# Mixer input projection: V of the windowed branch written block-interleaved at the store, and the default Strassen product order used for this projection

A Trainium2 kernel in Tile, reviewed for correctness before it was run.

## The reference

~~~python
import jax, jax.numpy as jnp
from jax import lax
import numpy as np
D_MODEL = 1024
BATCH = 1
SEQ = 1024
DEPTH = 1
HEAD_DIM = 64
NA_HEADS = 8
NB_HEADS = 8
NB_KV_HEADS = 2
GRID_W = 64
NA_KH_MAX = 8
NA_KW = 16
WIN = 128
BLOCK = 128
ROPE_THETA = 10000.0
D_FF = 2816
EPS = 1e-6
WIDTH_A = NA_HEADS * HEAD_DIM
WIDTH_BQ = NB_HEADS * HEAD_DIM
WIDTH_BKV = NB_KV_HEADS * HEAD_DIM
D_IN = 3 * WIDTH_A + WIDTH_BQ + 2 * WIDTH_BKV + 2 * D_MODEL
SPLITS = (WIDTH_A, 2 * WIDTH_A, 3 * WIDTH_A,
          3 * WIDTH_A + WIDTH_BQ,
          3 * WIDTH_A + WIDTH_BQ + WIDTH_BKV,
          3 * WIDTH_A + WIDTH_BQ + 2 * WIDTH_BKV,
          3 * WIDTH_A + WIDTH_BQ + 2 * WIDTH_BKV + D_MODEL)
kernel_name = "hybrid_natten_swa_gated_macaron"
def rms_norm(x, g):
    xf = x.astype(jnp.float32)
    y = xf * lax.rsqrt(jnp.mean(xf * xf, axis=-1, keepdims=True) + EPS)
    return (y * g.astype(jnp.float32)).astype(x.dtype)
def swiglu(x, w_gate, w_up, w_down):
    return (jax.nn.silu(x @ w_gate) * (x @ w_up)) @ w_down
def rope(x, pos):
    half = x.shape[-1] // 2
    inv = ROPE_THETA ** (-jnp.arange(half, dtype=jnp.float32) / half)
    ang = pos.astype(jnp.float32)[:, None] * inv[None, :]
    cos = jnp.cos(ang)[None, :, None, :]
    sin = jnp.sin(ang)[None, :, None, :]
    x1 = x[..., :half].astype(jnp.float32)
    x2 = x[..., half:].astype(jnp.float32)
    out = jnp.concatenate([x1 * cos - x2 * sin, x2 * cos + x1 * sin], axis=-1)
    return out.astype(x.dtype)
def neighbourhood_attention_2d(q, k, v, rpb):
    B, T, H, dh = q.shape
    rows = T // GRID_W
    kh = min(NA_KH_MAX, rows)
    q = q.reshape(B, rows, GRID_W, H, dh)
    k = k.reshape(B, rows, GRID_W, H, dh)
    v = v.reshape(B, rows, GRID_W, H, dh)
    cols = jnp.arange(GRID_W)
    col_start = jnp.clip(cols - NA_KW // 2, 0, GRID_W - NA_KW)
    col_idx = col_start[:, None] + jnp.arange(NA_KW)[None, :]
    col_off = col_idx - cols[:, None] + (NA_KW - 1)
    rpb = rpb.astype(jnp.float32)
    scale = dh ** -0.5
    def row_block(args):
        r, q_r = args
        rs = jnp.clip(r - kh // 2, 0, rows - kh)
        k_slab = lax.dynamic_slice_in_dim(k, rs, kh, axis=1)
        v_slab = lax.dynamic_slice_in_dim(v, rs, kh, axis=1)
        k_g = k_slab[:, :, col_idx]
        v_g = v_slab[:, :, col_idx]
        row_off = rs + jnp.arange(kh) - r + (NA_KH_MAX - 1)
        bias = rpb[:, row_off[None, :, None], col_off[:, None, :]]
        s = jnp.einsum('bchd,bicjhd->bhcij', q_r, k_g).astype(jnp.float32) * scale
        s = s + bias[None]
        p = jax.nn.softmax(s.reshape(B, H, GRID_W, kh * NA_KW), axis=-1)
        p = p.reshape(B, H, GRID_W, kh, NA_KW).astype(v.dtype)
        return jnp.einsum('bhcij,bicjhd->bchd', p, v_g)
    out = lax.map(row_block, (jnp.arange(rows), jnp.moveaxis(q, 1, 0)))
    return jnp.moveaxis(out, 0, 1).reshape(B, T, H * dh)
def windowed_gqa_sink(q, k, v, sink):
    B, T, Hq, dh = q.shape
    Hkv = k.shape[2]
    G = Hq // Hkv
    nb = T // BLOCK
    qb = q.reshape(B, nb, BLOCK, Hkv, G, dh)
    def band(a):
        ap = jnp.pad(a, ((0, 0), (BLOCK, BLOCK), (0, 0), (0, 0)))
        ab = ap.reshape(B, nb + 2, BLOCK, Hkv, dh)
        return jnp.concatenate([ab[:, :-2], ab[:, 1:-1], ab[:, 2:]], axis=2)
    kb = band(k)
    vb = band(v)
    qpos = jnp.arange(nb)[:, None] * BLOCK + jnp.arange(BLOCK)[None, :]
    kpos = jnp.arange(nb)[:, None] * BLOCK - BLOCK + jnp.arange(3 * BLOCK)[None, :]
    kp = kpos[:, None, :]
    mask = (jnp.abs(qpos[:, :, None] - kp) <= WIN) & (kp >= 0) & (kp < T)
    s = jnp.einsum('bnqhgd,bnkhd->bnhgqk', qb, kb).astype(jnp.float32) * (dh ** -0.5)
    s = jnp.where(mask[None, :, None, None], s, -jnp.inf)
    sink_l = sink.astype(jnp.float32).reshape(Hkv, G)[None, None, :, :, None, None]
    m = jnp.maximum(jnp.max(s, axis=-1, keepdims=True), sink_l)
    e = jnp.exp(s - m)
    p = e / (jnp.sum(e, axis=-1, keepdims=True) + jnp.exp(sink_l - m))
    o = jnp.einsum('bnhgqk,bnkhd->bnqhgd', p.astype(v.dtype), vb)
    return o.reshape(B, T, Hq * dh)
def setup_inputs(seed: int = 0) -> dict:
    key = jax.random.key(seed)
    ks = jax.random.split(key, 20)
    f32 = jnp.float32
    def w(k, shape, fan_in):
        return jax.random.normal(k, shape, f32) * (fan_in ** -0.5)
    def gain(k, shape):
        return 1.0 + 0.02 * jax.random.normal(k, shape, f32)
    return {
        "x": jax.random.normal(ks[0], (BATCH, SEQ, D_MODEL), f32),
        "ffn1_norm": gain(ks[1], (DEPTH, D_MODEL)),
        "ffn1_w_gate": w(ks[2], (DEPTH, D_MODEL, D_FF), D_MODEL),
        "ffn1_w_up": w(ks[3], (DEPTH, D_MODEL, D_FF), D_MODEL),
        "ffn1_w_down": w(ks[4], (DEPTH, D_FF, D_MODEL), D_FF),
        "mix_norm": gain(ks[5], (DEPTH, D_MODEL)),
        "w_in": w(ks[6], (DEPTH, D_MODEL, D_IN), D_MODEL),
        "na_rpb": 0.1 * jax.random.normal(ks[7], (DEPTH, NA_HEADS, 2 * NA_KH_MAX - 1, 2 * NA_KW - 1), f32),
        "sink_logit": 0.5 * jax.random.normal(ks[8], (DEPTH, NB_HEADS), f32),
        "w_branch_a": w(ks[9], (DEPTH, WIDTH_A, D_MODEL), WIDTH_A),
        "w_branch_b": w(ks[10], (DEPTH, WIDTH_BQ, D_MODEL), WIDTH_BQ),
        "w_out": w(ks[11], (DEPTH, D_MODEL, D_MODEL), D_MODEL),
        "ffn2_norm": gain(ks[12], (DEPTH, D_MODEL)),
        "ffn2_w_gate": w(ks[13], (DEPTH, D_MODEL, D_FF), D_MODEL),
        "ffn2_w_up": w(ks[14], (DEPTH, D_MODEL, D_FF), D_MODEL),
        "ffn2_w_down": w(ks[15], (DEPTH, D_FF, D_MODEL), D_FF),
        "final_norm": gain(ks[16], (D_MODEL,)),
    }
def reference(x, ffn1_norm, ffn1_w_gate, ffn1_w_up, ffn1_w_down, mix_norm, w_in, na_rpb,
              sink_logit, w_branch_a, w_branch_b, w_out, ffn2_norm, ffn2_w_gate, ffn2_w_up,
              ffn2_w_down, final_norm):
    B, T, _ = x.shape
    pos = jnp.arange(T)
    h = x
    for l in range(DEPTH):
        h = h + 0.5 * swiglu(rms_norm(h, ffn1_norm[l]), ffn1_w_gate[l], ffn1_w_up[l], ffn1_w_down[l])
        u = rms_norm(h, mix_norm[l])
        z = u @ w_in[l]
        qa, ka, va, qb, kb, vb, ga, gb = jnp.split(z, SPLITS, axis=-1)
        qa = qa.reshape(B, T, NA_HEADS, HEAD_DIM)
        ka = ka.reshape(B, T, NA_HEADS, HEAD_DIM)
        va = va.reshape(B, T, NA_HEADS, HEAD_DIM)
        ya = neighbourhood_attention_2d(qa, ka, va, na_rpb[l])
        qb = rope(qb.reshape(B, T, NB_HEADS, HEAD_DIM), pos)
        kb = rope(kb.reshape(B, T, NB_KV_HEADS, HEAD_DIM), pos)
        vb = vb.reshape(B, T, NB_KV_HEADS, HEAD_DIM)
        yb = windowed_gqa_sink(qb, kb, vb, sink_logit[l])
        merged = jax.nn.sigmoid(ga) * (ya @ w_branch_a[l]) + jax.nn.sigmoid(gb) * (yb @ w_branch_b[l])
        h = h + merged @ w_out[l]
        h = h + 0.5 * swiglu(rms_norm(h, ffn2_norm[l]), ffn2_w_gate[l], ffn2_w_up[l], ffn2_w_down[l])
    return rms_norm(h, final_norm)
_drawn_inputs = setup_inputs
def setup_inputs(seed=0):
    import zlib
    import numpy as np
    out = dict(_drawn_inputs(seed))
    spreads = {}
    factors = {'ffn1_norm': 6.131,
     'mix_norm': 8.0,
     'na_rpb': 7.705,
     'sink_logit': 8.0,
     'ffn2_norm': 7.302,
     'final_norm': 2.86}
    for name, (base, spread) in spreads.items():
        noise = np.random.default_rng([zlib.crc32(name.encode()), seed]).standard_normal(out[name].shape)
        drawn = base * np.exp(spread * noise) if base else spread * noise
        out[name] = __import__('jax').numpy.asarray(drawn.astype(out[name].dtype))
    for name, factor in factors.items():
        out[name] = (out[name] * factor).astype(out[name].dtype)
    return out
~~~

## The kernel before

This version passed the check below.

Parts that the change does not touch are left out, as marked.

~~~python
from contextlib import ExitStack
import numpy as np
import concourse.bass as bass
import concourse.tile as tile
from concourse import mybir
from concourse.masks import make_identity
from concourse._compat import with_exitstack
F32 = mybir.dt.float32
F32R = mybir.dt.float32r
AF = mybir.ActivationFunctionType
ALU = mybir.AluOpType
P = 128
T = 1024
D = 1024
NC8 = D // P
NTT = T // P
FF = 2816
NF = FF // P
HD = 64
GW = 64
ROWS = T // GW
NEG = -1.0e30
BIG = 1.0e38
EPS = 1e-6
QA, KA, VA, QB, KVB, GA, GB = 0, 512, 1024, 1536, 2048, 2304, 3328
# ... lines 26 to 28 left out
def trunk_kernel(ctx, tc, x, xt, n1, wg1, wu1, wd1, nm, win, rpb, sink, wa, wb, wo,
# ... lines 30 to 33 left out
    const = ctx.enter_context(tc.tile_pool(name="const", bufs=1))
    main = ctx.enter_context(tc.tile_pool(name="main", bufs=1))
    ps = ctx.enter_context(tc.tile_pool(name="ps", bufs=4, space=bass.MemoryType.PSUM))
    dram = ctx.enter_context(tc.tile_pool(name="dram", bufs=1, space=bass.MemoryType.DRAM))
# ... lines 38 to 41 left out
    ident = const.tile([P, P], F32, name="ident")
    make_identity(nc, ident)
    nhalf4 = const.tile([P, 4], F32, name="nhalf")
# ... lines 45 to 47 left out
    fa = main.tile([P, 4096], F32, name="fa")
    fx = {}
    def new_fx(k, dt=F32):
        fx[k] = main.tile([P, 1024], dt, tag=f"fx{k}", bufs=1, name=nm_("fx"))
        return fx[k]
    def new_ar(g, dt=F32R):
        ar[g] = main.tile([P, 4, 1024], dt, tag=f"ar{g}", bufs=1, name=nm_("ar"))
# ... lines 55 to 57 left out
    def bank(tag):
        return ps.tile([P, 512], F32, tag=tag, name=nm_(tag))
    def raw4():
        return main.tile([P, 1024], F32, tag="raw", bufs=4, name=nm_("raw"))
    def xs4():
        return main.tile([P, 1024], F32, tag="xs", bufs=2, name=nm_("xs"))
    def ws4():
        return main.tile([P, 1024], F32R, tag="ws", bufs=8, name=nm_("ws"))
    def split(dst_hi, dst_lo, src, eng=None):
        nc.scalar.copy(dst_hi, src)
        (eng or nc.vector).tensor_tensor(dst_lo, src, f32v(dst_hi), op=ALU.subtract)
    def load_split(h, l, src_ap, a, b, r=None, eng=None):
        n = a * b
        r = raw4() if r is None else r
        nc.sync.dma_start(r[:, :n].rearrange("p (a b) -> p a b", a=a), src_ap)
        split(h[:, :n], l[:, :n], r[:, :n], eng)
        return (h[:, :n].rearrange("p (a b) -> p a b", a=a), l[:, :n].rearrange("p (a b) -> p a b", a=a))
    def w_cols(w, c0, n=P):
        return w[:, c0:c0 + n].rearrange("(c p) f -> p c f", p=P)
    def load_w(w, c0, r=None, eng=None):
        return load_split(ws4(), ws4(), w_cols(w, c0), w.shape[0] // P, P, r, eng)
    def load_gain(g):
        gb = const.tile([P, 1152], F32, tag="gain", bufs=1, name=nm_("gain"))
        nc.sync.dma_start(gb[:, :D], g.partition_broadcast(P))
        return gb[:, :D]
    def normed(h, gb, xs=None, parts=1):
        xs = xs4() if xs is None else xs
        w = D // parts
        cols = [slice(i * w, (i + 1) * w) for i in range(parts)]
        st = const.tile([P, 4], F32, tag="st", bufs=4, name=nm_("st"))
        for i, c in enumerate(cols):
            nc.scalar.activation(xs[:, c], h[:, c], AF.Square, scale=D ** -0.5, accum_out=st[:, i:i + 1])
        if parts == 2:
            nc.gpsimd.tensor_tensor(st[:, 0:1], st[:, 0:1], st[:, 1:2], op=ALU.add)
        nc.gpsimd.tensor_scalar(st[:, 0:1], st[:, 0:1], EPS, None, op0=ALU.add)
        nc.gpsimd.tensor_tensor(st[:, 2:3], st[:, 0:1], nhalf, op=ALU.pow)
        for c in cols:
            nc.vector.scalar_tensor_tensor(out=xs[:, c], in0=h[:, c], scalar=st[:, 2:3], in1=gb[:, c],
                                           op0=ALU.mult, op1=ALU.mult)
        return xs
    def turned(xs):
        pts = []
        for half in range(2):
            pt = bank("d")
            for c in range(4):
                nc.tensor.transpose(pt[:, c * P:(c + 1) * P], xs[:, (half * 4 + c) * P:(half * 4 + c + 1) * P], ident)
            pts.append(pt.rearrange("p (c t) -> p c t", c=4))
        return pts
    def mm3(banks, first, last, lhs, rhs, **kw):
        for b, r in zip(banks, rhs):
            nc.tensor.matmul(b, lhs[0], r[0], start=first, stop=False, **kw)
        for b, r in zip(banks, rhs):
            nc.tensor.matmul(b, lhs[0], r[1], start=False, stop=False, **kw)
        for b, r in zip(banks, rhs):
            nc.tensor.matmul(b, lhs[1], r[0], start=False, stop=last, **kw)
    def drain(gen, n=1 << 30):
        for _ in range(n):
            if next(gen, gen) is gen:
                return
    def res(t):
        return fx[t] if t < 4 else fa[:, (t - 4) * 1024:(t - 3) * 1024]
    def transition(pre, gain, turn_tile, post, halves=1, ahead=2):
        h, xs = {}, {}
        n = NTT // halves
        for base in range(0, NTT, n):
            for t in (base, base + 1):
                h[t] = pre(t)
            xs[base] = normed(h.pop(base), gain)
            yield
            for t in range(base, base + n):
# ... lines 128 to 135 left out
                yield
        post(NTT - 1)
    B11, B21, T2, T1, B22, T3, T4 = range(7)
    def rhs(o):
        return [ar[o][:, k:k + 2, :].rearrange("p a (b t) -> p (a b) t", b=2) for k in (0, 2)]
    kept = []
    def to_strassen(t, xs):
        pa, pb = turned(xs)
        tt = t % 4
        cols = slice(tt * P, (tt + 1) * P)
        def put(o, src, eng=None):
            h, l = rhs(o)
            split(h[:, :, cols], l[:, :, cols], src, eng)
        x11 = res(tt)[:, :512].rearrange("p (c t) -> p c t", c=4)
        x21 = res(tt)[:, 512:].rearrange("p (c t) -> p c t", c=4)
        if t < 4:
            put(B11, pa)
            put(B21, pb)
            nc.scalar.copy(x11, pa)
            nc.scalar.copy(x21, pb)
            return
        t1 = res(t)[:, :512].rearrange("p (c t) -> p c t", c=4)
        t2 = res(t)[:, 512:].rearrange("p (c t) -> p c t", c=4)
        nc.vector.tensor_tensor(t1, pa, x11, op=ALU.subtract)
        put(T1, t1)
        nc.vector.tensor_tensor(t2, pb, t1, op=ALU.subtract)
        put(T2, t2)
        put(B22, pb)
        nc.vector.tensor_tensor(x11, t2, x11, op=ALU.subtract)
        nc.vector.tensor_tensor(x21, x21, t2, op=ALU.subtract)
        if kept:
            x12 = main.tile([P, 512], F32, tag="s1", bufs=1, name=nm_("s1"))
            nc.scalar.copy(x12.rearrange("p (c t) -> p c t", c=4), pa)
            nc.sync.dma_start(kept[0][t - 4], x12)
    def strassen_rest():
        for o, k in ((T3, 0), (T4, 512)):
            h, l = rhs(o)
            for tt in range(4):
                cols = slice(tt * P, (tt + 1) * P)
                split(h[:, :, cols], l[:, :, cols], res(tt)[:, k:k + 512].rearrange("p (c t) -> p c t", c=4))
    NP = NF // 2
    PRODUCTS = ("P1", "P2", "P5", "P6", "P7", "P3", "P4")
    RIGHT = dict(P1=B11, P2=B21, P6=T2, P5=T1, P7=T3, P3=B22, P4=T4)
    def products(src, n, after, at_end, extra, ring, by_hand=False, order=PRODUCTS):
        seq = [(i, p, m) for i in range(n) for p in order for m in range(2)]
        early = [(i, p, m) for i in (range(2, 5) if by_hand else range(3)) for p in ("P1", "P2") for m in range(2)]
        if by_hand:
            early = [(i, p, m) for p in ("P2", "P1") for i in range(2) for m in range(2)] + early
        shared = (2, 3, 4) if by_hand else (2,)
        seq = early + [s for s in seq if s not in early]
        raws, ahead, lhs, snap, bks = {}, {}, {}, [{} for _ in range(n)], [{} for _ in range(n)]
        nraw, nsn = [0], [0]
        def raw_slot():
            r = nraw[0] % (4 + len(extra))
            nraw[0] += 1
            return res(extra[r - 4]) if r >= 4 else raw4()
        def sn(kept=False):
            if kept:
                return main.tile([P, 512], F32, tag="hs", bufs=6, name=nm_("hs"))
            k = ring[nsn[0] % len(ring)]
            nsn[0] += 1
            return res(k // 2)[:, k % 2 * 512:k % 2 * 512 + 512]
        def load(i, m, half, k=None):
            if k is not None:
                nraw[0] = k
            r = raws[i, m, half] = raw_slot()
            fetch(r, i, m, half)
        def load_ahead(i):
            for m in range(2):
                ahead[i, m] = main.tile([P, 1024], F32, tag="ws", bufs=8, name=nm_("ahead"))
                fetch(ahead[i, m], i, m, 0)
        def load_early(i, m, r, part):
            if i:
                ahead[i, m] = r
                fetch(r, i, m, 0)
            else:
                if (0, m, 0) not in raws:
                    raws[0, m, 0] = raw_slot()
                fetch(raws[0, m, 0], i, m, 0, slice(4 * part, 4 * part + 4))
        def fetch(r, i, m, half, part=slice(0, NC8)):
            nc.sync.dma_start(r.rearrange("p (c f) -> p c f", f=P)[:, part], src(i, m, half)[:, part])
        def pieces(q):
            i, p, m = seq[q]
            if i and (i, p, m) in early:
                a = ahead[i, m][:, 512 if p == "P2" else 0:][:, :512]
                todo = {}
            else:
                for half in range(1 if by_hand and (i, p, m) in early else 2):
                    if (i, m, half) not in raws:
                        load(i, m, half)
                r1, r2 = raws[i, m, 0], raws.get((i, m, 1))
                a11, a12, a21, a22 = [None if r is None else r[:, k:k + 512] for r in (r1, r2) for k in (0, 512)]
                a = dict(P1=a11, P2=a12, P6=a11, P7=a21, P3=a12, P4=a22).get(p)
                if p == "P5":
                    a = main.tile([P, 512], F32, tag="s1", bufs=1, name=nm_("s1"))
                todo = dict(P5=dict(a=(a, a21, a22, ALU.add), b=(a21, a11, a21, ALU.subtract), c=(a11, a, a11, ALU.subtract)),
                            P3=dict(a=(a12, a12, a11, ALU.subtract))).get(p, {})
            w = []
            def hi():
                w.append(ws4())
                nc.scalar.copy(w[0][:, :512], a)
            def lo():
                nc.vector.tensor_tensor(w[0][:, 512:], a, f32v(w[0][:, :512]), op=ALU.subtract)
                lhs[q] = w[0]
            def op(d, x, y, o):
                nc.vector.tensor_tensor(d, x, y, op=o)
            return {k: (lambda t=todo[k]: op(*t)) if k in todo else dict(hi=hi, lo=lo)[k]
                    for k in ("a", "hi", "lo", "b", "c") if k in todo or len(k) == 2}
        def prep(q):
            if q < len(seq):
                for f in pieces(q).values():
                    f()
        def multiply(q):
            i, p, m = seq[q]
            w = lhs.pop(q)
            h, l = rhs(RIGHT[p])
            first = p in ("P1", "P2", "P5")
            if p in ("P1", "P6", "P7", "P4"):
                if i in shared and p == "P6":
                    first = True
                if first:
                    bks[i]["W", m] = bank("d" if i in shared and p == "P1" else "g")
                b = bks[i]["W", m]
            elif p == "P2":
                if i in shared:
                    bks[i]["X", m] = bks[i]["W", m]
                    first = False
                else:
                    bks[i]["X", m] = bank("d" if i or by_hand else "g")
                b = bks[i]["X", m]
            else:
                if p == "P5":
                    bks[i]["Y", m] = bank("d")
                b = bks[i]["Y", m]
# ... lines 270 to 275 left out
        def prep_until(n):
            while done[0] < min(n, len(seq)):
                prep(done[0])
                done[0] += 1
        begun, ended, half_done = [0], [0], {}
        def finish(q):
            if q not in half_done:
                half_done[q] = after(*seq[q], bks[seq[q][0]], snap[seq[q][0]], sn)
            return half_done[q] or iter(())
        def run():
            while begun[0] < len(seq):
                q = begun[0]
                begun[0] += 1
                prep_until(q + (1 if q < 4 else 2 if q < len(early) else 6 if by_hand and seq[q][0] <= 4 else 8))
                yield from multiply(q)
                while ended[0] < begun[0]:
                    drain(finish(ended[0]))
                    at_end(len(seq) - 1 - ended[0])
                    ended[0] += 1
        def hand_over(n):
# ... lines 296 to 307 left out
    def hidden(wg, wu, at_end, ring=(8, 9, 10, 11), by_hand=False):
        shared = (2, 3, 4) if by_hand else (2,)
        rooms = {}
        def room(i, key, m, sn):
            if not by_hand or i < 2 or (i, key) == (2, "P1"):
                return sn(True)
            if (i, key) not in rooms:
                rooms[i, key] = f32v(ws4()) if i == 4 else xs4() if key == "11" else \
                    const.tile([P, 1152], F32, tag="gain", bufs=1, name=nm_("kept"))
            return rooms[i, key][:, m * 512:m * 512 + 512]
        def put(i, p, src):
            nc.gpsimd.dma_start(hid[PRODUCTS.index(p), i], src)
        def after(i, p, m, bks, snap, sn):
            p1 = snap.get(("P1", m))
            if by_hand and i < 2 and p == "P2":
# ... lines 323 to 391 left out
    def pair_slots(s):
        return slot(s), slot(s + 1)
    def load_pair(dst, src, eng=None):
        r = raw4()
        nc.sync.dma_start(r, src)
        split(dst[0], dst[1], r, eng)
    SOURCE = dict(P1="B11", P2="B21", P5="B11", P6="B11", P3="B22", P7="B12", P4="B21")
    class Down:
        ORDER = ("P2", "P1", "P5", "P6", "P3", "P7", "P4")
        def __init__(self, n, w, scale, place, left=None, dram=None, loads={}, ring=(22, 24, 26), shift=0):
            self.n, self.w, self.scale, self.place, self.left, self.dram, self.loads = n, w, scale, place, left, dram, loads
            self.seq = [(k, p) for k in self.ORDER for p in range(n)]
# ... lines 404 to 457 left out
        def prep_until(self, n):
            while self.done < min(n, len(self.seq)):
                self.prep(self.done)
                self.done += 1
        def at_end(self, n):
            if n == 10:
                self.load_blocks("B11")
# ... lines 465 to 505 left out
        def into(self, tr, prods):
# ... lines 507 to 517 left out
            drain(tr)
    def down_ffn(wd, src):
        place = {n: [divmod(h0 + p, 8) for p in range(NP)] for n, h0 in (("B11", 0), ("B22", NP), ("B21", NP + 7), ("B12", 2 * NP + 7))}
        place["B22"][7:] = [(f"xs{k // 2}", k % 2) for k in range(4)]
# ... lines 522 to 528 left out
    hid = dram.tile([len(PRODUCTS), NP, P, 512], F32, name="hid")
# ... lines 530 to 535 left out
    e_d = dram.tile([8, 8, 31, 24], F32, name="e_d")
    bias_d = dram.tile([8, P, 384], F32, name="bias_d")
# ... lines 538 to 549 left out
    LOADS = """
# ... lines 551 to 553 left out
    TABLE = """
# ... lines 555 to 590 left out
    def first_stage():
        load, _, _, _, pieces, (multiply, finish), hand_over, load_early = hg
        n1c = const.tile([P, NC8], F32, name="n1c")
        ones = const.tile([P, 1], F32, name="ones")
# ... lines 595 to 599 left out
        for token in LOADS.split():
# ... lines 601 to 606 left out
            elif op == "k":
                nc.sync.dma_start(toks[:, t - 4], x2[t])
            elif op == "h":
                load(0, t, 1, 2 + t)
            else:
                k = 2 * (t - 1) + a[1]
                load_early(t, a[1], early[k // 4][:, k % 4] if t else None, a[-1])
        room = [xs4(), xs4()]
        sq = [room[k // 2][:, k % 2 * 512:k % 2 * 512 + 512] for k in range(4)]
        place = (0, 1, 2, 3, 1, 2, 3, 1)
        sums = {1: (0, 1), 2: (0, 2), 3: (0, 3), 4: (0, 1), 5: (0, 2), 6: (3, 1)}
        st = [[const.tile([P, 4], F32, tag="st", bufs=4, name=nm_("st")) for _ in range(2)] for _ in range(2)]
# ... lines 619 to 622 left out
        RIGHTS = dict(B11=B11, B21=B21, B22=B22, T1=T1, T2=T2, T3=T3, T4=T4)
        BLOCKS = dict(B11=(0, 0), B21=(0, 1), B22=(1, 1), T1=(1, 0), T2=(1, 1), T3=(0, 0), T4=(0, 1))
        def do(op, a):
            if op == "square":
                n, c = int(a[0]), int(a[1])
                nc.scalar.activation(sq[place[4 * (1 - n) + c]], block(c, 0, n), AF.Square, scale=D ** -0.5)
            elif op == "add":
                d, e = [sq[k] for k in sums[int(a[0])]]
                nc.vector.tensor_tensor(d, d, e, op=ALU.add)
            elif op == "sum":
                i = int(a[0])
                if i == 0:
                    mean.append(bank("g"))
                for k in range(4):
                    nc.tensor.matmul(mean[0][:, k:k + 1], sq[3 * i][:, k * P:(k + 1) * P], ones, start=i + k == 0, stop=i == 1,
                                     skip_group_check=True)
            elif op == "eps":
                i = int(a[0])
                nc.vector.tensor_scalar(st[i][1], st[1][0] if i else mean[0][:, :4], EPS, None, op0=ALU.add)
            elif op == "pow":
                i = int(a[0])
                nc.gpsimd.tensor_tensor(st[i][0], st[i][1], nhalf4, op=ALU.pow)
            elif op == "spread":
                i = int(a[0])
                r[i] = bank("d" if i else "g")
                for k in range(4):
                    nc.tensor.transpose(r[i][:, k * P:(k + 1) * P], st[i][0][:, k:k + 1].to_broadcast([P, P]), ident)
            elif op == "stat":
                t = int(a[0])
                nc.scalar.activation(toks[:, t - 4], toks[:, t - 4], AF.Square, scale=D ** -0.5,
                                     accum_out=st[1][0][:, t - 4:t - 3])
            elif op == "keep":
                rms["row"] = main.tile([P, 512], F32, tag="s1", bufs=1, name=nm_("s1"))
                nc.scalar.copy(rms["row"], r[0])
            elif a[0] == "X":
                c = int(a[1])
                h, l = [v[:, c, :] for v in rhs(B21)]
                if op == "hi":
                    nc.scalar.activation(h, block(c, 0, 1), AF.Copy, scale=n1c[:, 4 + c:5 + c])
                else:
                    nc.vector.scalar_tensor_tensor(out=l, in0=block(c, 0, 1), scalar=n1c[:, 4 + c:5 + c], in1=f32v(h),
                                                   op0=ALU.mult, op1=ALU.subtract)
            elif op == "y":
                n, h, c = int(a[0][0]) - 1, int(a[0][1]) - 1, int(a[1])
                d, k = block(c, h, n), 4 * n + c
                nc.vector.scalar_tensor_tensor(out=d, in0=d, scalar=n1c[:, k:k + 1],
                                               in1=rms["row"] if (n, h) == (1, 0) else r[h], op0=ALU.mult, op1=ALU.mult)
            elif op == "t":
                c = int(a[1])
                y11, y21, y12, y22 = block(c, 0, 0), block(c, 0, 1), block(c, 1, 0), block(c, 1, 1)
                d, u, v = {"1": (y12, y12, y11), "2": (y22, y22, y12), "3": (y11, y22, y11), "4": (y21, y21, y22)}[a[0]]
                nc.vector.tensor_tensor(d, u, v, op=ALU.subtract)
            elif a[0] in RIGHTS:
                c = int(a[1])
                src, g = block(c, *BLOCKS[a[0]]), RIGHTS[a[0]]
                if ar[g].dtype != F32R:
                    new_ar(g)
                h, l = [v[:, c, :] for v in rhs(RIGHTS[a[0]])]
                if op == "hi":
                    nc.scalar.copy(h, src)
                else:
                    nc.vector.tensor_tensor(l, src, f32v(h), op=ALU.subtract)
            elif op == "load":
                i, m, half = [int(k) for k in a]
                load(i, m, half, {(0, 0): 4, (0, 1): 5, (1, 0): 6}[m, half])
            else:
                q = int(a[1]), a[0], int(a[2])
                if op == "mm":
                    if q not in mm:
                        mm[q] = multiply(*q)
                    drain(mm[q], 1)
                elif op == "x":
                    drain(finish(*q), 1)
                else:
                    if q not in pc:
                        pc[q] = pieces(*q)
                    pc[q].pop(op)()
        keep_busy(28)
        for token in TABLE.split():
            op, a = token.split(":")
            do(op, a.split("."))
        hand_over(30)
    E = mybir.EngineType
    with tc.manual_schedule(engines={E.DVE, E.Activation, E.PE, E.SP, E.Pool}):
        first_stage()
    tc.no_sync_barrier()
    drain(hg[2])
    h_d = dram.tile([T, D], F32, name="h_d")
    z_d = dram.tile([GA, T], F32, name="z_d")
    zr_d = dram.tile([5, P, T], F32, name="zr_d")
    zs_d = [dram.tile([NC8 * P, T], F32R, name=f"zs_d{k}") for k in range(2)]
    g_d = dram.tile([2 * D, T], F32, name="g_d")
    u_d = dram.tile([4, P, 512], F32, name="u_d")
    y_d = dram.tile([D, T], F32, name="y_d")
    kept.append(u_d)
    gain = load_gain(nm[0])
    mix = {}
    groups = [[(12, 13), (14, 15)], [(16, 17), (0, 1)], [(4, 5), (8, 9)], [(2, 3), (6, 7)], [(10, 11), (18, 19)]]
    NG = len(groups)
    gates = [dc for dc in [*range(8, 16), *range(8)] if 18 + dc not in sum((p for g in groups for p in g), ())]
    def store_z(i, p, m, bks, snap, sn):
        a, b = groups[i][m]
        def put(ch, n, c):
            cols = slice(n * 512, (n + 1) * 512)
            if ch < 8:
                h, l = [main.tile([P, 512], F32R, tag="hs", bufs=6, name=nm_("hs")) for _ in range(2)]
                split(h, l, c)
                for d, t in zip(zs_d, (h, l)):
                    nc.gpsimd.dma_start(d[ch * P:(ch + 1) * P, cols], t)
            elif ch < 18:
                nc.gpsimd.dma_start(z_d[ch * P:(ch + 1) * P, cols], c)
            else:
                nc.gpsimd.dma_start(g_d[(ch - 18) * P:(ch - 17) * P, cols], c)
        key, src, ch, n = dict(P1=("11", "W", a, 0), P2=("11", "X", a, 0), P5=("22", "Y", b, 1), P6=("21", "W", a, 1),
                               P7=("22", "W", b, 1), P3=("21", "Y", a, 1), P4=("12", "W", b, 0))[p]
        scale = 0.125 if ch in (0, 1, 2, 3, 12, 13, 14, 15) else 1.0
        bk = bks[src, m]
        if p == "P1" and i == 2:
            snap["P1", m] = sn(True)
            nc.scalar.copy(snap["P1", m], bk)
            return
        add = None
        if p in ("P2", "P7", "P3") and not (p == "P2" and i == 2):
            c = add = snap[key, m]
        else:
            c = snap[key, m] = sn()
            if p != "P2":
                add = snap.get(("P1", m))
        if add is None:
            nc.scalar.mul(c, bk, scale)
        else:
            nc.vector.scalar_tensor_tensor(out=c, in0=bk, scalar=scale, in1=add, op0=ALU.mult, op1=ALU.add)
        if p in ("P2", "P7", "P3", "P4"):
            put(ch, n, c)
    def down1(t):
        if t >= 4:
            down.tail(t - 4)
        nc.sync.dma_start(h_d[t * P:(t + 1) * P, :], res(t))
        return res(t)
    def rope(k):
        r0 = (12 + k) * P
        if "rope" not in mix:
            mix["rope"] = [new_fx(i) for i in range(2)]
            for i in range(2):
                nc.sync.dma_start(mix["rope"][i], c_rope[i])
        x, y = xs4(), xs4()
        nc.sync.dma_start(x, z_d[r0:r0 + P, :])
        for q in range(4):
            o = r0 + 32 * (q ^ 1)
            nc.sync.dma_start(y[32 * q:32 * q + 32, :], z_d[o:o + 32, :])
        nc.vector.tensor_tensor(x, x, mix["rope"][0], op=ALU.mult)
        nc.vector.tensor_tensor(y, y, mix["rope"][1], op=ALU.mult)
        nc.vector.tensor_tensor(x, x, y, op=ALU.add)
        nc.gpsimd.dma_start(zr_d[k], x)
    def by_block(a):
        return a.rearrange("p (b j x) -> p j b x", b=NTT, x=16)
    def in_block(a):
        return a.rearrange("p (j b x) -> p j b x", b=NTT, x=16)
    def v_b():
        mix["vb"] = [new_fx(k, F32R).rearrange("p (t d) -> p t d", t=NTT) for k in (0, 1)]
        mix["vr"] = xs4()
        nc.sync.dma_start(mix["vr"], z_d[17 * P:18 * P, :])
    def order_v():
        r = xs4()
        nc.scalar.copy(in_block(r), by_block(mix["vr"]))
        mix["vr"] = r
    def turn_v():
        r = mix["vr"]
        for n in range(2):
            pt = bank("g")
            for i in range(4):
                nc.tensor.transpose(pt[:, i * P:(i + 1) * P], r[:, (4 * n + i) * P:(4 * n + i + 1) * P], ident)
            pt = pt.rearrange("p (b s d) -> p b s d", s=2, d=HD)
            for s in range(2):
                v = mix["vb"][s][:, 4 * n:4 * n + 4, :]
                split(v[:, :, :HD], v[:, :, HD:], pt[:, :, s, :])
    def halves(a):
        return a[:HD], a[HD:]
    def hi_q(src, dst, k):
        nc.scalar.copy(halves(dst)[k], halves(src)[k])
    def lo_q(src, dst, k, eng=nc.vector):
        eng.tensor_tensor(halves(dst)[1 - k], halves(src)[k], f32v(halves(dst)[k]), op=ALU.subtract)
    def load_twice(src):
        r = raw4()
        for a in halves(r):
            nc.sync.dma_start(a, src)
        return r
    def kd_b():
        return [slot(8), slot(9)]
    def kl_b():
        return [slot(10), slot(11)]
    def qs_b(t):
        return slot((12, 13, 14, 15, 20, 21, 22, 23)[t]).rearrange("p (h k) -> p h k", h=8)
    def keep_u():
        h, l = rhs(T4)
        for i in range(2):
            r = raw4()
            nc.sync.dma_start(r.rearrange("p (t f) -> p t f", t=2), u_d[2 * i:2 * i + 2].rearrange("t p f -> p t f"))
            cols = slice(i * 256, i * 256 + 256)
            v = [a[:, :, cols].rearrange("p c (t x) -> p c t x", t=2) for a in (h, l)]
            split(v[0], v[1], r.rearrange("p (t c x) -> p c t x", t=2, c=4))
    def k_b():
        for k in range(2):
            r = load_twice(zr_d[4, k * HD:(k + 1) * HD, :])
            split(in_block(kd_b()[k]), in_block(kl_b()[k]), by_block(r))
    def q_b(n):
        if n == 0:
            mix["q"] = [raw4() for _ in range(4)]
            for c in range(4):
                nc.sync.dma_start(mix["q"][c], zr_d[c])
        for c in range(4):
            src = by_block(mix["q"][c])[:, 4 * n:4 * n + 4]
            for k in range(2):
                dst = ar[3 + 2 * n][:, :, (4 * k + c) * P:(4 * k + c + 1) * P].rearrange("p t (b x) -> p t b x", x=16)
                hi_q(src, dst, k)
                lo_q(src, dst, k)
    def gate_first():
        mix["gate"] = load_w(win[0], GA + gates[0] * P, xs4())
    hooks = {}
    def at_end(n):
        for f, *a in hooks.get(n, ()):
            f(*a)
    def hook(n, *f):
        hooks.setdefault(n, []).append(f)
    for c in range(4):
        hook(14 * (NG - 1) - 8 - 3 * c, rope, c)
    hook(14 * (NG - 2) - 6, rope, 4)
    hook(14 * (NG - 2) - 12, v_b)
    hook(14 * (NG - 2) - 24, order_v)
    hook(14 * (NG - 3) - 12, turn_v)
    hook(7, q_b, 0)
    hook(6, k_b)
    hook(4, q_b, 1)
    hook(2, gate_first)
    hook(1, keep_u)
    pg = products(lambda i, m, half: w_cols(win[0], groups[i][m][half] * P), NG, store_z, at_end, (2, 3), range(8, 16),
                  order=("P1", "P2", "P5", "P6", "P7", "P4", "P3"))
    down.into(transition(down1, gain, to_strassen, behind(pg), 2), pg)
    kept.clear()
    strassen_rest()
    masks = const.tile([P, 1152], F32, tag="gain", bufs=1, name=nm_("masks"))
    mask_a = masks[:, :768].rearrange("p (s k) -> p s k", s=2)
    mask_b = masks[:, 768:]
    nc.sync.dma_start(mask_a, c_mask_a.rearrange("s p k -> p s k"))
    nc.sync.dma_start(mask_b, c_mask_b)
    sk = main.tile([P, 8], F32, name="sk")
    nc.sync.dma_start(sk, sink[0].partition_broadcast(P))
    nsk = main.tile([P, 8], F32, name="nsk")
    nc.vector.tensor_scalar_mul(nsk, sk, -1.0)
    drain(pg[2])
    mix["lo"] = main.tile([P, 512], F32, tag="s1", bufs=1, name=nm_("s1")).rearrange("p (k s t) -> p k s t", k=2, s=2)
    heads_a = {}
    def bias_slot(s):
        return fa[:, 768 * s:768 * s + 768].rearrange("p (e k) -> p e k", e=2)
    def load_bias(s, h):
        braw = raw4()[:, :384]
        nc.sync.dma_start(braw, bias_d[h])
        for e in range(2):
            nc.vector.tensor_tensor(bias_slot(s)[:, e, :].rearrange("p (d r w) -> p d r w", d=3, r=ROWS),
                                    braw.rearrange("p (r d w) -> p d r w", d=3, w=8),
                                    mask_a[:, e, :].rearrange("p (d r w) -> p d r w", d=3, r=ROWS), op=ALU.add)
    def prep_a(hp):
        slots = [slot(k) for k in ((12, 13, 14, 15, 20, 21) if hp % 2 == 0 else (22, 23, 8, 9, 10, 11))]
        qs, kd, kl = slots[0:2], slots[2:4], slots[4:6]
        def head(k, base, lo):
            r0 = (base + hp) * P + k * HD
            return zs_d[lo][r0:r0 + HD, :]
        for k in range(2):
            for lo, dst in enumerate((kd, kl)):
                for a in halves(dst[k]):
                    nc.gpsimd.dma_start(a, head(k, 4, lo))
            for lo in range(2):
                nc.gpsimd.dma_start(halves(qs[k])[k ^ lo], head(k, 0, lo))
            yield
        r = raw4()
        nc.sync.dma_start(r, z_d[(8 + hp) * P:(9 + hp) * P, :])
        yield
        yield
# ... lines 901 to 915 left out
    def gate(dc, steps):
        w = mix.pop("gate")
        bs = [bank("g"), bank("g")]
        for k, c in enumerate((4, 5, 6, 7, 0, 1, 2, 3)):
            mm3(bs, k == 0, k == NC8 - 1, (w[0][:, c, :], w[1][:, c, :]), [u_half(c, n) for n in range(2)])
            yield
            if k in steps:
                steps[k]()
        gt = xs4()
        for n in range(2):
            nc.scalar.copy(gt[:, n * 512:(n + 1) * 512], bs[n])
        nc.gpsimd.dma_start(g_d[dc * P:(dc + 1) * P, :], gt)
    def fetch_branch(r, w, dc):
        nc.sync.dma_start(r.rearrange("p (c f) -> p c f", f=P), w_cols(w, dc * P))
        return r
    def branch_w(w, dc, eng=None, r=None):
        t = ws4()
        if r is None:
            r = fetch_branch(raw4()[:, :512], w, dc)
        split(t[:, :512], t[:, 512:], r, eng)
        return [t[:, k:k + 512].rearrange("p (c f) -> p c f", f=P) for k in (0, 512)]
    Y_A, Y_B = ((12, 13), (14, 15), (20, 21), (22, 23)), ((4, 5), (6, 7), (0, 1), (2, 3))
# ... lines 938 to 942 left out
    def fetch_y(r0):
        mix["y", r0] = raw4()
        nc.sync.dma_start(mix["y", r0], y_d[r0:r0 + P, :])
    def split_y(slots, r0, eng):
        h, l = [slot(k) for k in slots]
        r = mix.pop(("y", r0))
        if r0 < 512:
            r = in_block(r)
            h, l = by_block(h), by_block(l)
        split(h, l, r, eng)
    a_order = [dc for p in range(4) for dc in (p, p + 4)]
    a_mm, a_raw = [], {}
    def branch_a(i):
        w = branch_w(wa[0], a_order[i], nc.gpsimd, a_raw.get(i))
        bs = [bank("gd"[i % 2]) for _ in range(2)]
        a_mm.append((bs, branch_mm(bs, w, Y_A)))
    def merged(dc):
        return slot((16, 17, 18, 19, 24, 25, 26, 27)[dc])
    def gate_b(dc):
        rb = xs4()
        nc.sync.dma_start(rb, g_d[D + dc * P:D + (dc + 1) * P, :])
        nc.scalar.activation(rb, rb, AF.Sigmoid)
        return rb
    def branch_b():
        for c in range(2, 4):
            split_y(Y_B[c], c * P, nc.vector if c == 2 else nc.gpsimd)
        for g in (4, 6):
            new_ar(g, F32)
# ... lines 971 to 996 left out
    def small(name, n=2):
        return main.tile([P, 2], F32, tag=name, bufs=n, name=nm_(name))
# ... lines 999 to 1135 left out
    left_d = dram.tile([4, 4, P, 512], F32, name="left_d")
# ... lines 1137 to 1196 left out
    LO, HI = slice(0, 512), slice(512, 1024)
# ... lines 1198 to 1201 left out
    def begin(t):
        y, st = late[t] = raw4() if t in (5, 7) else xs4(), const.tile([P, 4], F32, tag="st", bufs=4, name=nm_("st"))
# ... lines 1204 to 1206 left out
    def rest(t):
# ... lines 1208 to 1210 left out
        nc.gpsimd.tensor_tensor(st[:, 2:3], st[:, 0:1], nhalf, op=ALU.pow)
    def scale(t):
        y, st = late[t]
        nc.vector.scalar_tensor_tensor(out=y[:, LO], in0=res(t)[:, LO], scalar=st[:, 2:3], in1=gain[:, LO],
# ... lines 1215 to 1229 left out
def _consts():
# ... lines 1231 to 1235 left out
    rope = np.stack([np.tile(cos.T, (4, 1)), np.tile(np.concatenate([-sin.T, sin.T]), (2, 1))]).astype(np.float32)
# ... lines 1237 to 1257 left out
_INS = ['x', 'xt', 'ffn1_norm', 'ffn1_w_gate', 'ffn1_w_up', 'ffn1_w_down', 'mix_norm', 'w_in', 'na_rpb', 'sink_logit',
        'w_branch_a', 'w_branch_b', 'w_out', 'ffn2_norm', 'ffn2_w_gate', 'ffn2_w_up', 'ffn2_w_down', 'final_norm']
_OUTS = [((1, 1024, 1024), 'float32')]
def kernel(**inputs):
# ... lines 1262 to 1276 left out
    for name, v in data.items():
        a = np.ascontiguousarray(v)
        arrays[f"in_{name}_dram"] = a
        args.append(nc.dram_tensor(f"in_{name}_dram", a.shape, mybir.dt.from_np(a.dtype), kind="ExternalInput").ap())
    for i, (shape, dtype) in enumerate(_OUTS):
        dt = mybir.dt.from_np(np.dtype(dtype))
        args.append(nc.dram_tensor(f"out_{i}_dram", shape, dt, kind="ExternalOutput").ap())
# ... lines 1284 to 1290 left out
~~~

## The change

The windowed attention needs its V channel in a block-interleaved column order, which a separate ScalarE pass (`order_v`) used to produce after the channel came back from DRAM. The change folds that permutation into `store_z`: channel 17 is evacuated from PSUM through permuted views and stored into `z_d` already in `in_block` order, so `v_b` loads it ready for `turn_v`. The extra pass, its hook and one `xs` buffer go away. The special `order` argument of `products` is removed as well, so the projection runs its seven products in the same order as the feed-forward layers.

~~~diff
--- before.py
+++ after.py
@@ -175,10 +175,10 @@
                 split(h[:, :, cols], l[:, :, cols], res(tt)[:, k:k + 512].rearrange("p (c t) -> p c t", c=4))
     NP = NF // 2
     PRODUCTS = ("P1", "P2", "P5", "P6", "P7", "P3", "P4")
     RIGHT = dict(P1=B11, P2=B21, P6=T2, P5=T1, P7=T3, P3=B22, P4=T4)
-    def products(src, n, after, at_end, extra, ring, by_hand=False, order=PRODUCTS):
-        seq = [(i, p, m) for i in range(n) for p in order for m in range(2)]
+    def products(src, n, after, at_end, extra, ring, by_hand=False):
+        seq = [(i, p, m) for i in range(n) for p in PRODUCTS for m in range(2)]
         early = [(i, p, m) for i in (range(2, 5) if by_hand else range(3)) for p in ("P1", "P2") for m in range(2)]
         if by_hand:
             early = [(i, p, m) for p in ("P2", "P1") for i in range(2) for m in range(2)] + early
         shared = (2, 3, 4) if by_hand else (2,)
@@ -719,8 +719,12 @@
     mix = {}
     groups = [[(12, 13), (14, 15)], [(16, 17), (0, 1)], [(4, 5), (8, 9)], [(2, 3), (6, 7)], [(10, 11), (18, 19)]]
     NG = len(groups)
     gates = [dc for dc in [*range(8, 16), *range(8)] if 18 + dc not in sum((p for g in groups for p in g), ())]
+    def by_block(a):
+        return a.rearrange("p (b j x) -> p j b x", b=NTT, x=16)
+    def in_block(a):
+        return a.rearrange("p (j b x) -> p j b x", b=NTT, x=16)
     def store_z(i, p, m, bks, snap, sn):
         a, b = groups[i][m]
         def put(ch, n, c):
             cols = slice(n * 512, (n + 1) * 512)
@@ -728,8 +732,11 @@
                 h, l = [main.tile([P, 512], F32R, tag="hs", bufs=6, name=nm_("hs")) for _ in range(2)]
                 split(h, l, c)
                 for d, t in zip(zs_d, (h, l)):
                     nc.gpsimd.dma_start(d[ch * P:(ch + 1) * P, cols], t)
+            elif ch == 17:
+                nc.gpsimd.dma_start(in_block(z_d[ch * P:(ch + 1) * P, :])[:, :, 4 * n:4 * n + 4, :],
+                                    c.rearrange("p (j b x) -> p j b x", b=4, x=16))
             elif ch < 18:
                 nc.gpsimd.dma_start(z_d[ch * P:(ch + 1) * P, cols], c)
             else:
                 nc.gpsimd.dma_start(g_d[(ch - 18) * P:(ch - 17) * P, cols], c)
@@ -747,12 +754,18 @@
         else:
             c = snap[key, m] = sn()
             if p != "P2":
                 add = snap.get(("P1", m))
+        o = c
+        if ch == 17:
+            bk = bk.rearrange("p (b j x) -> p b j x", b=4, x=16)
+            o, add = [a if a is None else a.rearrange("p (j b x) -> p b j x", b=4, x=16) for a in (c, add)]
         if add is None:
-            nc.scalar.mul(c, bk, scale)
+            nc.scalar.mul(o, bk, scale)
+        elif ch == 17:
+            nc.vector.tensor_tensor(o, bk, add, op=ALU.add)
         else:
-            nc.vector.scalar_tensor_tensor(out=c, in0=bk, scalar=scale, in1=add, op0=ALU.mult, op1=ALU.add)
+            nc.vector.scalar_tensor_tensor(out=o, in0=bk, scalar=scale, in1=add, op0=ALU.mult, op1=ALU.add)
         if p in ("P2", "P7", "P3", "P4"):
             put(ch, n, c)
     def down1(t):
         if t >= 4:
@@ -773,20 +786,12 @@
         nc.vector.tensor_tensor(x, x, mix["rope"][0], op=ALU.mult)
         nc.vector.tensor_tensor(y, y, mix["rope"][1], op=ALU.mult)
         nc.vector.tensor_tensor(x, x, y, op=ALU.add)
         nc.gpsimd.dma_start(zr_d[k], x)
-    def by_block(a):
-        return a.rearrange("p (b j x) -> p j b x", b=NTT, x=16)
-    def in_block(a):
-        return a.rearrange("p (j b x) -> p j b x", b=NTT, x=16)
     def v_b():
         mix["vb"] = [new_fx(k, F32R).rearrange("p (t d) -> p t d", t=NTT) for k in (0, 1)]
         mix["vr"] = xs4()
         nc.sync.dma_start(mix["vr"], z_d[17 * P:18 * P, :])
-    def order_v():
-        r = xs4()
-        nc.scalar.copy(in_block(r), by_block(mix["vr"]))
-        mix["vr"] = r
     def turn_v():
         r = mix["vr"]
         for n in range(2):
             pt = bank("g")
@@ -847,17 +852,15 @@
     for c in range(4):
         hook(14 * (NG - 1) - 8 - 3 * c, rope, c)
     hook(14 * (NG - 2) - 6, rope, 4)
     hook(14 * (NG - 2) - 12, v_b)
-    hook(14 * (NG - 2) - 24, order_v)
     hook(14 * (NG - 3) - 12, turn_v)
     hook(7, q_b, 0)
     hook(6, k_b)
     hook(4, q_b, 1)
     hook(2, gate_first)
     hook(1, keep_u)
-    pg = products(lambda i, m, half: w_cols(win[0], groups[i][m][half] * P), NG, store_z, at_end, (2, 3), range(8, 16),
-                  order=("P1", "P2", "P5", "P6", "P7", "P4", "P3"))
+    pg = products(lambda i, m, half: w_cols(win[0], groups[i][m][half] * P), NG, store_z, at_end, (2, 3), range(8, 16))
     down.into(transition(down1, gain, to_strassen, behind(pg), 2), pg)
     kept.clear()
     strassen_rest()
     masks = const.tile([P, 1152], F32, tag="gain", bufs=1, name=nm_("masks"))
~~~

## The check

The check is the build for the chip, then a run in the instruction-level simulator with its race detector on. The run must end, and the outputs must be finite and agree with the reference within bounds. The ways it can end:

A. it passes
B. a data race: two accesses to the same memory (SBUF, PSUM or DRAM) that nothing orders, a PSUM bank conflict among them
C. a semaphore race: a wait that different increments can meet, or an increment or clear that is not ordered with a wait and can change what the wait sees
D. deadlock or hang: instructions wait on each other for ever, whether the build finds the cycle, the simulator stops, or the run times out
E. NaN or inf turns up in an output or on the way
F. wrong values: finite, but they differ from the reference by more than the check allows
G. a read of memory that was never written or still holds another tile's data, or an access out of bounds
H. the build refuses the kernel: no space, an operand or instruction that the hardware rules do not allow, or a check of the builder such as low-precision accumulation
I. the chip stops the program with an error

## The review, before the run

**Channel 17 layout.** `groups[1][0]` is (16, 17), so channel 17 is `b`. It is written by P5 then P7 (n=1) and by P4 (n=0).
- A bank column is b'·128 + j·16 + x. The view `"p (b j x) -> p b j x"` with b=4 gives [128, 4, 8, 16], which matches `o`.
- The DMA puts it at j·128 + (4n+b')·16 + x, the order that `order_v` used to produce. This is correct.
- The scale for channel 17 is 1.0, so replacing `scalar_tensor_tensor` with `tensor_tensor` loses nothing.
- `add` is None at P5 and P4, because `snap["P1", m]` exists only for i == 2.

**Operand legality.** Three free dims on `tensor_tensor` and on ScalarE already occur in `k_b`. Only one input is in PSUM. The DMA folds to [128, 8, 64] with a contiguous last dim. Safe.

**`z_d` row 17, write before read.** `seq` has 70 entries: 12 early, then ten each for i=0, 1, 2 (12–21, 22–31, 32–41), then fourteen each for i=3 and i=4 (42–55, 56–69). Channel 17 is complete at q=30. `v_b` is at n=30, which is q=39, and `turn_v` is at q=53. Safe.

**Rope hooks under the new order.** Rows 12–15 are complete at q=21, and the first `rope` is at n=48, which is q=21, after `finish`. Row 16 is complete at q=28 and its `rope` runs at q=33. Safe.

**Rings.**
- `sn` hands out eight half-slots per group, and P3 allocates none, so the slots are the same as before.
- The `hs` copies of P1 for i=2 live two products longer, which leaves four of the six for the split pairs. That is enough.
- `xs` loses one user.
- All raw reads are emitted by `prep_until(70)` at q=62, before `q_b` takes the four raws.

**PSUM groups.** P3 accumulates in Y and P4 in W, so swapping them is independent. The second feed-forward layer appears to use this order already, with `shared = (2,)`.

**Operands overwritten by tail hooks.** This is where the order matters, because hooks reuse right-hand operands once their last product is emitted. `run` calls `at_end(len(seq) - 1 - ended[0])` after each product and before the next `multiply`. For i=4 the new order is P5 60–61, P6 62–63, P7 64–65, P3 66–67, P4 68–69.
- `hook(7, q_b, 0)` runs after q=62 and writes `ar[3]` (T1), last used by P5 at 61. Safe.
- `hook(6, k_b)` runs after q=63 and writes slots 8–11, which are `ar[2]` (T2) if four slots make one `ar`. P6 ended at 63. Safe.
- `hook(4, q_b, 1)` runs after q=65 and writes `ar[5]` (T3). P7 ended at 65. Safe.
- `hook(1, keep_u)` runs after q=68 and writes `h, l = rhs(T4)`. The two 256-column slices cover both halves completely. `RIGHT` has `P4=T4`, and P4 with m=1 is q=69, not yet emitted.

The removed order put P4 at 66–67 and P3 (B22) at 68–69, so T4 was dead when `keep_u` ran. Now P4 m=1 of the last group multiplies the saved x12 instead of T4.

Tile sees this as a legal sequence. The write waits for the q=68 reads, and the q=69 matmuls wait for the write. There is no race, no cycle and no unwritten read.

**Size of the damage.** q=69 is `(4, "P4", 1)` with group (18, 19). It produces channel 19, n=0, so gate A channels 128–255 for tokens 0–511 are wrong.
- T4 is x21 − x22 + x12 − x11. The operand error, x12 − T4, is x22 − x21 + x11.
- The mix gain is about 8, so the error has a spread near 14. Times √512/32, the gate pre-activation is off by roughly 10.
- The sigmoid keeps it finite but wrong. It passes through `merged`, `w_out` and the second feed-forward into the output, far above rounding.

Least trusted place: `hook(1, keep_u)` against P4 as the last product.

A 4%, B 1%, C 0.5%, D 1.5%, E 0.5%, F 88%, G 1%, H 3%, I 0.5%

Forecast: F.

## The result

The version gave wrong values.

~~~text
output 0 (1, 1024, 1024): relative error 8.752e-02 (under 2e-2 is asked for); farthest at (0, 334, 697): -2.6039350032806396 for -0.6436384320259094
~~~

## The repair

A later version passed the same check. Against the failing version:

~~~diff
--- before.py
+++ after.py
@@ -170,20 +170,20 @@
     def strassen_rest():
         for o, k in ((T3, 0), (T4, 512)):
             h, l = rhs(o)
             for tt in range(4):
                 cols = slice(tt * P, (tt + 1) * P)
                 split(h[:, :, cols], l[:, :, cols], res(tt)[:, k:k + 512].rearrange("p (c t) -> p c t", c=4))
     NP = NF // 2
     PRODUCTS = ("P1", "P2", "P5", "P6", "P7", "P3", "P4")
     RIGHT = dict(P1=B11, P2=B21, P6=T2, P5=T1, P7=T3, P3=B22, P4=T4)
-    def products(src, n, after, at_end, extra, ring, by_hand=False):
-        seq = [(i, p, m) for i in range(n) for p in PRODUCTS for m in range(2)]
+    def products(src, n, after, at_end, extra, ring, by_hand=False, last=PRODUCTS):
+        seq = [(i, p, m) for i in range(n) for p in (last if i == n - 1 else PRODUCTS) for m in range(2)]
         early = [(i, p, m) for i in (range(2, 5) if by_hand else range(3)) for p in ("P1", "P2") for m in range(2)]
         if by_hand:
             early = [(i, p, m) for p in ("P2", "P1") for i in range(2) for m in range(2)] + early
         shared = (2, 3, 4) if by_hand else (2,)
         seq = early + [s for s in seq if s not in early]
         raws, ahead, lhs, snap, bks = {}, {}, {}, [{} for _ in range(n)], [{} for _ in range(n)]
         nraw, nsn = [0], [0]
         def raw_slot():
             r = nraw[0] % (4 + len(extra))
@@ -853,19 +853,20 @@
         hook(14 * (NG - 1) - 8 - 3 * c, rope, c)
     hook(14 * (NG - 2) - 6, rope, 4)
     hook(14 * (NG - 2) - 12, v_b)
     hook(14 * (NG - 3) - 12, turn_v)
     hook(7, q_b, 0)
     hook(6, k_b)
     hook(4, q_b, 1)
     hook(2, gate_first)
     hook(1, keep_u)
-    pg = products(lambda i, m, half: w_cols(win[0], groups[i][m][half] * P), NG, store_z, at_end, (2, 3), range(8, 16))
+    pg = products(lambda i, m, half: w_cols(win[0], groups[i][m][half] * P), NG, store_z, at_end, (2, 3), range(8, 16),
+                  last=("P1", "P2", "P5", "P6", "P7", "P4", "P3"))
     down.into(transition(down1, gain, to_strassen, behind(pg), 2), pg)
     kept.clear()
     strassen_rest()
     masks = const.tile([P, 1152], F32, tag="gain", bufs=1, name=nm_("masks"))
     mask_a = masks[:, :768].rearrange("p (s k) -> p s k", s=2)
     mask_b = masks[:, 768:]
     nc.sync.dma_start(mask_a, c_mask_a.rearrange("s p k -> p s k"))
     nc.sync.dma_start(mask_b, c_mask_b)
     sk = main.tile([P, 8], F32, name="sk")
~~~

## Which parts matter

Each of these was run through the same check:

- only the part of the repair at lines 179 to 180 (from `def products(src, n, after, at_end, extra, ring, by_hand=False):`) of the failing version: gave wrong values, as before

## Why

**The fault.** The change deletes `order=("P1", "P2", "P5", "P6", "P7", "P4", "P3")` from the projection's `products` call. The projection therefore follows `PRODUCTS`, where P4 comes last. `hook(1, keep_u)` was left as it was, and it relies on P4 not being last.

**The count.** `seq` has 5 × 7 × 2 = 70 entries, and the early ones contain only P1 and P2. The last four entries are group 4's P3 at q=66 and 67, then its P4 at q=68 and 69. `run` emits `multiply(q)`, then `finish`, then `at_end(len(seq) - 1 - ended[0])`, and only then goes on to the next product. `at_end(1)` thus fires after q=68 and before q=69.

**The overwrite.** `keep_u` takes `h, l = rhs(T4)`. In its two trips it splits the saved `u_d` blocks into all 512 columns of both halves. `u_d` holds x12, the first four channel chunks of tokens 512–1023, stored in `to_strassen` under `if kept:`. `RIGHT` has `P4=T4`, so q=69 multiplies x12 where T4 = x21 − x22 + x12 − x11 was meant. Its operand is off by x22 − x21 + x11.

**How it reaches the output.** q=69 is `(4, "P4", 1)`. Its group is (18, 19), and `store_z` maps P4 to `("12", "W", b, 0)`: channel 19, tokens 0–511. Channel 19 goes to `g_d` as chunk 1 of the first gate. With mix gains near 8, the pre-activation is off by about 8 × √3 × √512 / 32 ≈ 10. The sigmoid keeps this finite, so the result is wrong numbers, measured as a relative error of 8.752e-02. The farthest element is at token 334, inside the half of the tokens that the fault can reach.

Nothing else objects, because the code as issued is consistent. The write to T4 waits for the reads of q=68, and q=69 waits for the write. The bytes were written and everything is ordered, but they are the wrong operand.

**The repair.** The new parameter `last` gives the last group its own order, and the call passes P4 before P3. In group 4, P4 is now q=66 and 67 and P3 is q=68 and 69. P3 reads B22, so T4 is dead when `keep_u` writes it. This removes the cause; it does not merely quiet the check.

Both hunks are needed. The signature and `seq` lines alone gave wrong values as before, since `last` defaults to `PRODUCTS` and the order does not change. The call line alone would pass a keyword that `products` does not accept (not run).

The other groups keep the new order, and the channel 17 permutation, its DMA and the loss of `order_v` are untouched. The later version passes with all of them, so they are not at fault. Moving `keep_u` to a hook after the final product might serve too (not run).

**Not settled.** No intermediate values are printed, so the corruption of channel 19 is derived, not observed. The count of the error's size is an estimate. Parts of `multiply` and `hand_over` are left out.

## On a chip

The chip would compute the same wrong gate values, because the overwrite is fixed by the order in which the code issues it and the dependencies enforce that order. No error or timing accident would be involved. This rests on the code alone; no chip run is shown.

## The review in hindsight

The review named the cause and the right letter. The deciding step was to list, for each tail hook that reuses a right-hand operand, the operand it overwrites and the last product that reads it, with entry numbers counted under the new order. `q_b` and `k_b` came out safe that way, and `hook(1, keep_u)` did not: it writes T4 after q=68 while P4 with m=1 is q=69.

It also compared with the removed order, which put P4 at 66–67, and this showed why the deleted argument had been needed. It then followed q=69 through `store_z` to channel 19 and tokens 0–511, and the reported token 334 lies in that range. The points it cleared around channel 17, the rings and the PSUM groups agree with the repaired version, which keeps those edits and passes.

## What to carry to other kernels

When a change reorders a sequence, or drops an argument that set its order, recount every hook that fires at a position in that sequence. For each hook, find the buffer it overwrites and the number of the last entry that reads that buffer. A buffer reused one step early under automatic dependency tracking can give finite wrong values with no race and no hang, as it did here. If a hook depends on the order of the last trip alone, keep that order for that trip, as the repair does, or move the hook and recount.
